# A change to a kernel

A Trainium2 kernel in Tile for eight cores. Each change is traced through the code before it is run; then its result is given, and at the end why.

## The inputs

From the reference program:

~~~python
D_MODEL = 2048
BATCH = 1
SEQ = 256
DEPTH = 1
N_META = 16
GDN_HEADS = 16
GDN_DK = 128
GDN_DV = 128
CONV_K = 4
CHUNK = 64
FOX_HEADS = 16
FOX_DH = 128
Q_BLOCK = 128
D_FF = 4 * D_MODEL
NORM_EPS = 1e-6
GDN_QK = GDN_HEADS * GDN_DK
GDN_V = GDN_HEADS * GDN_DV
GDN_CONV_DIM = 2 * GDN_QK + GDN_V
FOX_W = FOX_HEADS * FOX_DH
IN_SPLITS = (GDN_CONV_DIM, GDN_V, GDN_HEADS, GDN_HEADS, 3 * FOX_W, FOX_HEADS, D_MODEL, D_MODEL)
N_IN = sum(IN_SPLITS)
IN_SPLIT_IDX = tuple(int(i) for i in np.cumsum(IN_SPLITS)[:-1])
kernel_name = "gdn_fox_gated_hybrid_block"
_drawn_inputs = setup_float32
def setup_float32(seed: int = 0) -> dict:
    key = jax.random.key(0)
    ks = jax.random.split(key, 20)
    f32 = jnp.float32
    nrm = lambda k, shape, scale: jax.random.normal(k, shape, f32) * scale
    gain = lambda k, shape: 1.0 + 0.02 * jax.random.normal(k, shape, f32)
    x = nrm(ks[0], (BATCH, SEQ, D_MODEL), 1.0)
    meta_tokens = nrm(ks[1], (N_META, D_MODEL), 1.0)
    mix_norm_g = gain(ks[2], (DEPTH, D_MODEL))
    w_in = nrm(ks[3], (DEPTH, D_MODEL, N_IN), D_MODEL ** -0.5)
    conv_w = nrm(ks[4], (DEPTH, CONV_K, GDN_CONV_DIM), CONV_K ** -0.5)
    a_log = jnp.log(jax.random.uniform(ks[5], (DEPTH, GDN_HEADS), f32, 1.0, 16.0))
    dt = jnp.exp(jax.random.uniform(ks[6], (DEPTH, GDN_HEADS), f32, math.log(1e-3), math.log(1e-1)))
    dt_bias = dt + jnp.log(-jnp.expm1(-dt))
    gdn_norm_g = gain(ks[7], (DEPTH, GDN_DV))
    w_o_gdn = nrm(ks[8], (DEPTH, GDN_V, D_MODEL), GDN_V ** -0.5)
    fox_q_norm_g = gain(ks[9], (DEPTH, FOX_DH))
    fox_k_norm_g = gain(ks[10], (DEPTH, FOX_DH))
    fox_f_bias = jax.random.uniform(ks[11], (DEPTH, FOX_HEADS), f32, 3.0, 6.0)
    w_o_fox = nrm(ks[12], (DEPTH, FOX_W, D_MODEL), FOX_W ** -0.5)
    w_out = nrm(ks[13], (DEPTH, D_MODEL, D_MODEL), D_MODEL ** -0.5)
    mlp_norm_g = gain(ks[14], (DEPTH, D_MODEL))
    w_up = nrm(ks[15], (DEPTH, D_MODEL, D_FF), D_MODEL ** -0.5)
    w_down = nrm(ks[16], (DEPTH, D_FF, D_MODEL), D_FF ** -0.5)
    final_norm_g = gain(ks[17], (D_MODEL,))
    return {"x": x, "meta_tokens": meta_tokens, "mix_norm_g": mix_norm_g, "w_in": w_in,
            "conv_w": conv_w, "a_log": a_log, "dt_bias": dt_bias, "gdn_norm_g": gdn_norm_g,
            "w_o_gdn": w_o_gdn, "fox_q_norm_g": fox_q_norm_g, "fox_k_norm_g": fox_k_norm_g,
            "fox_f_bias": fox_f_bias, "w_o_fox": w_o_fox, "w_out": w_out, "mlp_norm_g": mlp_norm_g,
            "w_up": w_up, "w_down": w_down, "final_norm_g": final_norm_g}
def setup_float32(seed=0):
    import zlib
    import numpy as np
    out = dict(_drawn_inputs(seed))
    spreads = {}
    factors = {'mix_norm_g': 4.657,
     'gdn_norm_g': 8.0,
     'fox_q_norm_g': 8.0,
     'fox_k_norm_g': 8.0,
     'mlp_norm_g': 12.695,
     'final_norm_g': 7.906}
    for name, (base, spread) in spreads.items():
        noise = np.random.default_rng([zlib.crc32(name.encode()), seed]).standard_normal(out[name].shape)
        drawn = base * np.exp(spread * noise) if base else spread * noise
        out[name] = __import__('jax').numpy.asarray(drawn.astype(out[name].dtype))
    for name, factor in factors.items():
        out[name] = (out[name] * factor).astype(out[name].dtype)
    return out
def setup_inputs():
    return {k: jnp.asarray(v).astype(jnp.bfloat16) for k, v in setup_float32(0).items()}
~~~

## The kernel

This version passes the check below.

~~~python
import numpy as np
import ml_dtypes
import concourse.bass as bass
from concourse import mybir
BF = mybir.dt.bfloat16
F32 = mybir.dt.float32
AF = mybir.ActivationFunctionType
OP = mybir.AluOpType
AX = mybir.AxisListType
G8 = [list(range(8))]
ALL = ("core_a", "core_b", "hbm")
EPS = 1e-6
SC = 128.0 ** -0.5
NL = 272
TOK = [(0, 80), (80, 96), (176, 96)]
KW = (176, 272)
def input_shard_spec():
    return {
        "w_o_gdn": (None, None, ALL),
        "w_o_fox": (None, None, ALL),
        "w_out": (None, None, ALL),
        "w_up": (None, None, ALL),
        "w_down": (None, None, ALL),
        "a_log": (None, ALL),
        "dt_bias": (None, ALL),
        "fox_f_bias": (None, ALL),
        "mlp_norm_g": (None, ALL),
        "final_norm_g": (ALL,),
    }
def _consts():
    i = np.arange(128)
    tri = (i[:, None] <= i[None, :]).astype(np.float32)
    ident = np.eye(128, dtype=np.float32)
    strict = (i[:, None] < i[None, :]).astype(np.float32)
    lv = []
    b = 1
    while b < 128:
        r, c = i[:, None] // b, i[None, :] // b
        lv.append(((r % 2 == 1) & (c == r - 1)).astype(np.float32) + ident)
        b *= 2
    q = np.arange(128)
    fm = [np.where(np.arange(w)[None, :] <= q[:, None] + o, 0.0, -1e30) for w, o in zip(KW, (16, 144))]
    bf = [ident, tri, strict, np.ones((128, 128), np.float32), lv[0].T] + lv + fm
    return np.concatenate(bf, 1).astype(ml_dtypes.bfloat16)
def kernel(tc, ins, outs):
    nc = tc.nc
    out = outs[0]
    pid = nc.partition_id()
    cb_d = nc.inline_tensor(_consts(), name="cb_const")
    nc.scalar.preload_act_table_set("natural_log_exp_and_others")
    act, dve, pool, pe = nc.scalar, nc.vector, nc.gpsimd, nc.tensor
    with (
        tc.sbuf_pool(name="sb", bufs=1) as sb,
        tc.sbuf_pool(name="wk", bufs=2) as wk,
        tc.tile_pool(name="psp", bufs=3, space=bass.MemoryType.PSUM) as psp,
        tc.tile_pool(name="psx", bufs=2, space=bass.MemoryType.PSUM) as psx,
        tc.tile_pool(name="psi", bufs=3, space=bass.MemoryType.PSUM) as psi,
    ):
        def T(shape, dt, name, tag=None):
            return sb.tile(shape, dt, name=name, tag=tag or name)
        def W(shape, dt, name, tag=None):
            return wk.tile(shape, dt, name=name, tag=tag or name)
        def PP():
            return psp.tile([128, 512], F32, name="pp", tag="pp")
        def PX():
            return psx.tile([128, 512], F32, name="px", tag="px")
        def PXB():
            return psx.tile([128, 1024], BF, name="pxb", tag="px")
        def PI():
            return psi.tile([128, 512], F32, name="pi", tag="pi")
        def PIB():
            return psi.tile([128, 1024], BF, name="pib", tag="pi")
        def rsqrt(dst, src, scale, mul=1.0):
            act.activation(dst, src, AF.Ln, bias=eps_t[0:src.shape[0], 0:1], scale=scale)
            return act.activation(dst, dst, AF.Exp, scale=-0.5, bias=0.0)
        def dep(late, early):
            tc.add_manual_dep(late.ins, early.ins.name, mybir.DependencyInfo(mybir.DependencyClass.Sync, mybir.DependencyReason.DATA), reason="dma order")
        xt = [T([128, 2048], BF, f"x{i}", t) for i, t in enumerate(("s4a", "s4b", "s4c"))]
        junk = T([128, 2048], BF, "junk", "w_gb")
        CB = 12 * 128 + sum(KW)
        cb = T([128, CB], BF, "cb")
        vecg = T([16, 128], BF, "vecg")
        vec = T([24, 128], BF, "vec")
        vec2 = T([5, 128], BF, "vec2")
        cf = T([128, 384], F32, "cf")
        identf, trif, onesf = (cf[:, 128 * i:128 * i + 128] for i in range(3))
        pool.memset(onesf, 1.0)
        pool.affine_select(out=identf, in_=onesf, pattern=[[-1, 128]], compare_op=OP.is_equal, fill=0.0, base=0, channel_multiplier=1)
        pool.affine_select(out=trif, in_=onesf, pattern=[[1, 128]], compare_op=OP.is_ge, fill=0.0, base=0, channel_multiplier=-1)
        pool.tensor_copy(out=cb[:, 0:128], in_=identf)
        nc.scalar.dma_start(out=vecg[:, :], in_=ins["mix_norm_g"][0].rearrange("(k p) -> k p", p=128))
        nc.sync.dma_start(out=xt[0][16:80, :], in_=ins["x"][0, 0:64, :])
        nc.scalar.dma_start(out=xt[0][0:16, :], in_=ins["meta_tokens"][:, :])
        nc.sync.dma_start(out=xt[1][0:96, :], in_=ins["x"][0, 64:160, :])
        nc.sync.dma_start(out=xt[2][0:96, :], in_=ins["x"][0, 160:256, :])
        ident = cb[:, 0:128]
        tri = cb[:, 128:256]
        strict = cb[:, 256:384]
        onesb = cb[:, 384:512]
        m1T = cb[:, 512:640]
        lvl = [cb[:, 640 + 128 * i:768 + 128 * i] for i in range(7)]
        fm = [cb[:, 1536:1536 + KW[0]], cb[:, 1536 + KW[0]:]]
        w_in = ins["w_in"][0]
        wq = []
        def wdma(out_, in_, lag=3):
            wq.append(nc.sync.dma_start(out=out_, in_=in_))
            if len(wq) > lag:
                dep(wq[-1], wq[-1 - lag])
        def wload(name, col, parts=1):
            t = T([128, 16, 256], BF, name)
            n = 16 // parts
            for a in range(parts):
                wdma(t[:, n * a:n * a + n, :], w_in[n * 128 * a:n * 128 * (a + 1), bass.ds(pid * 256 + col, 256)].rearrange("(k p) c -> p k c", p=128))
            return t
        w_gk = wload("w_gk", 2048, 4)
        nc.sync.dma_start(out=cb[:, 128:512], in_=cb_d[:, 128:512])
        wsf = T([128, 16, 48], BF, "wsf")
        with nc.allow_non_contiguous_dma(reason="per-head columns"):
            nc.sync.dma_start(out=wsf[:, :, 0:32], in_=w_in[:, 8192:8224].rearrange("(k p) c -> p k c", p=128))
            nc.sync.dma_start(out=wsf[:, :, 32:48], in_=w_in[:, 14368:14384].rearrange("(k p) c -> p k c", p=128))
        for s in range(3):
            pool.dma_start(
                out=vec[8 * s:8 + 8 * s, :],
                in_=ins["conv_w"][0][:, bass.ds(pid * 256 + 2048 * s, 256)].rearrange("t (h d) -> t h d", h=2))
        sml = T([128, 6], BF, "sml")
        for i, nme in enumerate(("a_log", "dt_bias", "fox_f_bias")):
            pool.dma_start(out=sml[:, 2 * i:2 * i + 2], in_=ins[nme][0:1, :].to_broadcast([128, 2]))
        for i, nme in enumerate(("gdn_norm_g", "fox_q_norm_g", "fox_k_norm_g")):
            pool.dma_start(out=vec2[i:i + 1, :], in_=ins[nme][0:1, :])
        pool.dma_start(out=vec2[3:5, :], in_=ins["mlp_norm_g"][0].rearrange("(k p) -> k p", p=128))
        w_gv = wload("w_gv", 4096, 4)
        nc.sync.dma_start(out=cb[:, 512:], in_=cb_d[:, 512:])
        w_gq = wload("w_gq", 0, 4)
        w_z = wload("w_z", 6144)
        w_fk = wload("w_fk", 8224 + 2048)
        w_fq = wload("w_fq", 8224)
        w_fv = wload("w_fv", 8224 + 4096)
        xown = T([128, 2, 256], BF, "xown")
        nc.sync.dma_start(out=xown[:], in_=ins["x"][0][:, bass.ds(pid * 256, 256)].rearrange("(t p) c -> p t c", p=128))
        eps_t = T([128, 1], F32, "eps_t")
        dve.memset(eps_t[:], EPS)
        warm = T([128, 400], BF, "warm", "w_ga")
        dve.memset(warm[:], 0.0)
        pw_ = PP()
        def spin(n):
            for _ in range(n):
                pe.matmul(pw_[:, 0:272], lhsT=warm[:, 0:128], rhs=warm[:, 128:400], start=True, stop=True)
        spin(17)
        pgm = PXB()
        pe.transpose(pgm[:, 0:16], vecg[:, :], ident[0:16, 0:16])
        gmix = T([128, 16], F32, "gmix")
        dve.tensor_copy(out=gmix[:], in_=pgm[:, 0:16])
        xTt = [T([128, 8, NL], BF, f"xT{i}") for i in range(2)]
        def xT(k, lo, hi):
            return xTt[k // 8][:, k % 8, lo:hi]
        gk_ps = [PP(), PP()]
        for ti, ((o, n), x_) in enumerate(zip(TOK, xt)):
            for a in range(2):
                pt = PIB()
                for k in range(8):
                    tr_i = pe.transpose(pt[:, n * k:n * k + n], x_[0:n, 1024 * a + 128 * k:1024 * a + 128 * k + 128], ident[0:n, 0:n])
                if ti == 0:
                    with tc.issue_after(tr_i.ins):
                        spin(3)
                xt_i = dve.tensor_tensor(
                    out=xTt[a][:, :, o:o + n], in0=pt[:, 0:8 * n].rearrange("p (k t) -> p k t", k=8),
                    in1=gmix[:, 8 * a:8 * a + 8].unsqueeze(2).to_broadcast([128, 8, n]), op=OP.mult)
        for ti, (o, n) in enumerate(TOK[0:2]):
            for a in range(4):
                for h in range(2):
                    for k in range(4 * a, 4 * a + 4):
                        gk_i = pe.matmul(gk_ps[h][:, o:o + n], lhsT=w_gk[:, k, 128 * h:128 * h + 128], rhs=xT(k, o, o + n), start=k == 0, stop=k == 15)
        ss = T([128, 3], F32, "ss")
        dve.memset(ss[:], 1.0)
        for i in range(3):
            n = TOK[i][1]
            act.activation(junk[0:n, :], xt[i][0:n, :], AF.Square, accum_out=ss[0:n, i:i + 1])
        rs = T([128, 3], F32, "rs")
        rs_i = rsqrt(rs[:], ss[:], 1.0 / 2048)
        prs = PX()
        for i, (o, n) in enumerate(TOK):
            with tc.issue_after(gk_i.ins):
                prs_i = pe.transpose(prs[:, o:o + n], rs[0:n, i:i + 1].to_broadcast([n, 128]), identf[0:n, 0:n])
        rsr = T([128, NL], F32, "rsr")
        dve.tensor_copy(out=rsr[:], in_=prs[:, 0:NL])
        for ti, (o, n) in enumerate(TOK[2:3]):
            for a in range(4):
                for h in range(2):
                    for k in range(4 * a, 4 * a + 4):
                        gk_i = pe.matmul(gk_ps[h][:, o:o + n], lhsT=w_gk[:, k, 128 * h:128 * h + 128], rhs=xT(k, o, o + n), start=k == 0, stop=k == 15)
        w_ga = wload("w_ga", 14384)
        w_gb = wload("w_gb", 16432)
        pv = PXB()
        pe.transpose(pv[:, 0:24], vec[:, :], ident[0:24, 0:24])
        vT = T([128, 24], F32, "vT")
        dve.tensor_copy(out=vT[:], in_=pv[:, 0:24])
        wsm = T([128, 16, 6], BF, "wsm")
        for j in range(3):
            with tc.issue_after(xt_i.ins):
                dve.tensor_copy(out=wsm[:, :, 2 * j:2 * j + 2], in_=wsf[:, :, bass.ds(pid * 2 + 16 * j, 2)])
        diag = T([128, 24, 128], BF, "diag", "w_d2")
        for s in (1, 2, 0):
            (dve if s == 1 else pool).tensor_tensor(
                out=diag[:, 8 * s:8 * s + 8, :], in0=ident.unsqueeze(1).to_broadcast([128, 8, 128]),
                in1=vT[:, 8 * s:8 * s + 8].unsqueeze(2).to_broadcast([128, 8, 128]), op=OP.mult)
        def proj(wt, h, lo=0):
            p = PP()
            n = NL - lo
            for k in range(16):
                pl = pe.matmul(p[:, 0:n], lhsT=wt[:, k, 128 * h:128 * h + 128], rhs=xT(k, lo, NL), start=k == 0, stop=k == 15)
            last_mm[0] = pl
            return p
        last_mm = [None]
        def sig_inv(dst, src):
            n = src.shape[1]
            e = W([128, 512], F32, "sge")
            dve.tensor_scalar(out=e[:, 0:n], in0=src, scalar1=-40.0, scalar2=None, op0=OP.max)
            act.activation(e[:, 0:n], e[:, 0:n], AF.Exp, scale=-1.0)
            act.activation(e[:, 0:n], e[:, 0:n], AF.Ln, bias=1.0)
            act.activation(dst, e[:, 0:n], AF.Exp, scale=-1.0)
        def conv_raw(ps, s):
            raw = W([128, NL + 3], BF, "raw", "raw" if s != 0 else "sge")
            pool.memset(raw[:, 0:3], 0.0)
            dve.tensor_tensor(out=raw[:, 3:], in0=ps[:, 0:NL], in1=rsr[:], op=OP.mult)
            return raw
        def conv_silu(raws, s):
            pcs, out_ = [], []
            for h in range(2):
                pc = PP()
                for t in range(4):
                    pe.matmul(pc[:, 0:NL], lhsT=diag[:, 8 * s + 2 * t + h, :], rhs=raws[h][:, t:t + NL], start=t == 0, stop=t == 3)
                pcs.append(pc)
            for h in range(2):
                e = W([128, NL], F32, "cv")
                dve.tensor_scalar(out=e[:], in0=pcs[h][:, 0:NL], scalar1=-40.0, scalar2=None, op0=OP.max)
                act.activation(e[:], e[:], AF.Exp, scale=-1.0)
                act.activation(e[:], e[:], AF.Ln, bias=1.0)
                sg = W([128, NL], BF, "sgb")
                act.activation(sg[:], e[:], AF.Exp, scale=-1.0)
                c = W([128, NL], BF, "cvb") if s != 2 else T([128, NL], BF, f"vTt{h}")
                dve.tensor_tensor(out=c[:], in0=pcs[h][:, 0:NL], in1=sg[:], op=OP.mult)
                out_.append((c, sg))
            return out_
        def colnorm(dst, t, scale, w, extra=None):
            sq = W([128, NL], BF, "sq")
            act.activation(sq[:, 0:w], t, AF.Square)
            pn_ = PX()
            pe.matmul(pn_[:, 0:w], lhsT=onesb, rhs=sq[:, 0:w], start=True, stop=True)
            rsqrt(dst, pn_[:, 0:w], scale)
        kT, qT, qd, knat, vnat = {}, {}, {}, {}, {}
        def to_nat(src, i, scale_ap, nm):
            o, n = TOK[i]
            pt = PXB()
            pe.transpose(pt[0:n, 0:128], src[:, o:o + n], ident)
            t = T([128, 128], BF, nm)
            if scale_ap is None:
                dve.tensor_copy(out=t[0:n, :], in_=pt[0:n, 0:128])
            else:
                act.activation(t[0:n, :], pt[0:n, 0:128], AF.Copy, scale=scale_ap)
            return t
        XTf = {}
        def inverse_all():
            aps, X, XTh = [], [None] * 3, [None] * 3
            for i, (o, n) in enumerate(TOK):
                ap = T([128, 2, 128], BF, f"apT{i}")
                for h in range(2):
                    pg = PI()
                    pe.matmul(pg[0:n, 0:n], lhsT=kT[h][:, o:o + n], rhs=kT[h][:, o:o + n], start=True, stop=True)
                    dve.scalar_tensor_tensor(out=ap[0:n, h, 0:n], in0=pg[0:n, 0:n], scalar=nbeta[0:n, i, h:h + 1], in1=DTs[i, h][0:n, 0:n], op0=OP.mult, op1=OP.mult)
                dve.tensor_tensor(out=ap[0:n, :, 0:n], in0=ap[0:n, :, 0:n], in1=ident[0:n, 0:n].unsqueeze(1).to_broadcast([n, 2, n]), op=OP.add)
                aps.append(ap)
            for L in range(7):
                Qs = []
                for i, (o, n) in enumerate(TOK):
                    pq = PI()
                    for h in range(2):
                        pe.matmul(pq[0:n, 128 * h:128 * h + n], lhsT=aps[i][0:n, h, 0:n], rhs=ident[0:n, 0:n] if L == 0 else X[i](h), start=True, stop=True)
                    Q = W([128, 2, n], BF, f"Q{i}")
                    pqv = pq[:, 0:256].rearrange("p (h c) -> p h c", h=2)
                    dve.tensor_tensor(out=Q[0:n, :, 0:n], in0=pqv[0:n, :, 0:n], in1=lvl[L][0:n, 0:n].unsqueeze(1).to_broadcast([n, 2, n]), op=OP.mult)
                    Qs.append(Q)
                for i, (o, n) in enumerate(TOK):
                    Q = Qs[i]
                    if L == 0:
                        XT = T([128, 2, 128], BF, f"xt0_{i}")
                        dve.tensor_tensor(out=XT[0:n, :, 0:n], in0=aps[i][0:n, :, 0:n], in1=m1T[0:n, 0:n].unsqueeze(1).to_broadcast([n, 2, n]), op=OP.mult)
                        X[i] = lambda h, Q=Q, n=n: Q[0:n, h, 0:n]
                        XTh[i] = lambda h, XT=XT, n=n: XT[0:n, h, 0:n]
                        continue
                    last = L == 6
                    px = PI()
                    pxv = px[:, :].rearrange("p (h t c) -> p h t c", h=2, t=2)
                    for h in range(2):
                        if not last:
                            pe.matmul(pxv[0:n, h, 0, 0:n], lhsT=XTh[i](h), rhs=Q[0:n, h, 0:n], start=True, stop=True)
                        pe.matmul(pxv[0:n, h, 1, 0:n], lhsT=Q[0:n, h, 0:n], rhs=XTh[i](h), start=True, stop=True)
                    if last:
                        XF = T([128, 2, 128], BF, f"xtf{i}")
                        act.activation(XF[0:n, :, 0:n], pxv[0:n, :, 1, 0:n], AF.Copy)
                        XTf[i] = XF
                    else:
                        XN = W([128, 2, 2, n], BF, f"XN{i}")
                        act.activation(XN[0:n, :, :, 0:n], pxv[0:n, :, :, 0:n], AF.Copy)
                        X[i] = lambda h, XN=XN, n=n: XN[0:n, h, 0, 0:n]
                        XTh[i] = lambda h, XN=XN, n=n: XN[0:n, h, 1, 0:n]
        ps = gk_ps
        nat = T([128, 3, 6], F32, "nat")
        dve.memset(nat[:], 0.0)
        pnt = PI()
        for k in range(16):
            nat_i = pe.matmul(pnt[0:6, 0:NL], lhsT=wsm[:, k, :], rhs=xT(k, 0, NL), start=k == 0, stop=k == 15)
        natT = T([6, NL], F32, "natT")
        dve.tensor_tensor(out=natT[:], in0=pnt[0:6, 0:NL], in1=rsr[0:6, :], op=OP.mult)
        pnn = PI()
        for i, (o, n) in enumerate(TOK):
            pe.transpose(pnn[0:n, 6 * i:6 * i + 6], natT[:, o:o + n], identf[0:6, 0:6])
        for i, (o, n) in enumerate(TOK):
            dve.tensor_copy(out=nat[0:n, i, :], in_=pnn[0:n, 6 * i:6 * i + 6])
        raws = [conv_raw(ps[h], 1) for h in range(2)]
        pv0 = proj(w_gv, 0)
        cs_ = conv_silu(raws, 1)
        cof = T([128, 4], F32, "cof")
        dve.memset(cof[:], -1.0)
        dep(act.activation(cof[:, 0:2], sml[:, 0:2], AF.Exp), rs_i)
        dve.tensor_scalar(out=cof[:, 0:2], in0=cof[:, 0:2], scalar1=-1.0, scalar2=None, op0=OP.mult)
        beta = T([128, 3, 2], F32, "beta")
        act.activation(beta[:], nat[:, :, 0:2], AF.Exp, scale=-1.0)
        dve.tensor_scalar(out=beta[:], in0=beta[:], scalar1=1.0, scalar2=None, op0=OP.add)
        dve.reciprocal(out=beta[:], in_=beta[:])
        nbeta = T([128, 3, 2], F32, "nbeta")
        dve.tensor_scalar(out=nbeta[:], in0=beta[:], scalar1=-1.0, scalar2=None, op0=OP.mult)
        sx = T([128, 3, 4], F32, "sx")
        dve.tensor_tensor(out=sx[:], in0=nat[:, :, 2:6], in1=sml[:, 2:6].unsqueeze(1).to_broadcast([128, 3, 4]), op=OP.add)
        dve.tensor_scalar(out=sx[:, :, 2:4], in0=sx[:, :, 2:4], scalar1=-1.0, scalar2=None, op0=OP.mult)
        sp = T([128, 3, 4], F32, "sp")
        act.activation(sp[:], sx[:], AF.Abs)
        act.activation(sp[:], sp[:], AF.Exp, scale=-1.0)
        act.activation(sp[:], sp[:], AF.Ln, bias=1.0)
        dve.scalar_tensor_tensor(out=sp[:], in0=sx[:], scalar=0.0, in1=sp[:], op0=OP.max, op1=OP.add)
        gl = T([128, 3, 4], F32, "gl")
        dve.tensor_tensor(out=gl[:], in0=sp[:], in1=cof[:].unsqueeze(1).to_broadcast([128, 3, 4]), op=OP.mult)
        cs = T([128, 3, 4], F32, "cs")
        for i, (o, n) in enumerate(TOK):
            pc = PI()
            pe.matmul(pc[0:n, 0:4], lhsT=trif[0:n, 0:n], rhs=gl[0:n, i, :], start=True, stop=i == 0)
            for j in range(i):
                m = TOK[j][1]
                pe.matmul(pc[0:n, 2:4], lhsT=onesf[0:m, 0:n], rhs=gl[0:m, j, 2:4], start=False, stop=j == i - 1)
            dve.tensor_copy(out=cs[0:n, i, :], in_=pc[0:n, 0:4])
        grow, fbias = [], []
        for h in range(2):
            pr = PI()
            for i, (o, n) in enumerate(TOK):
                pe.transpose(pr[:, o:o + n], cs[0:n, i, h:h + 1].to_broadcast([n, 128]), identf[0:n, 0:n])
            g_ = T([128, NL], F32, f"grow{h}")
            act.activation(g_[:], pr[:, 0:NL], AF.Copy)
            grow.append(g_)
        DTi, DTs = {}, {}
        for i, (o, n) in enumerate(TOK):
            d = W([128, 2, 128], F32, "dtmp")
            db = W([128, 2, 128], BF, "dtmb")
            for h in range(2):
                dve.tensor_scalar(out=d[0:n, h, 0:n], in0=grow[h][0:n, o:o + n], scalar1=cs[0:n, i, h:h + 1], scalar2=0.0, op0=OP.subtract, op1=OP.min)
            act.activation(db[0:n, :, 0:n], d[0:n, :, 0:n], AF.Exp)
            for D, mk, nme in ((DTs, strict, "dts"), (DTi, tri, "dti")):
                t = T([128, 2, 128], BF, f"{nme}{i}")
                dve.tensor_tensor(out=t[0:n, :, 0:n], in0=db[0:n, :, 0:n], in1=mk[0:n, 0:n].unsqueeze(1).to_broadcast([n, 2, n]), op=OP.mult)
                for h in range(2):
                    D[i, h] = t[:, h, :]
        for h, (c, sg) in enumerate(cs_):
            colnorm(sg[:], c[:], 1.0, NL)
            t = T([128, NL], BF, f"kT{h}")
            dve.tensor_tensor(out=t[:], in0=c[:], in1=sg[:], op=OP.mult)
            kT[h] = t
        inverse_all()
        ecs = T([128, 3, 2], F32, "ecs")
        necs = T([128, 3, 2], F32, "necs")
        kds = T([128, 3, 2], F32, "kds")
        egl = T([128, 3, 2], F32, "egl")
        for i, (o, n) in enumerate(TOK):
            act.activation(ecs[0:n, i, :], cs[0:n, i, 0:2], AF.Exp)
            dve.tensor_scalar(out=necs[0:n, i, :], in0=ecs[0:n, i, :], scalar1=-1.0, scalar2=None, op0=OP.mult)
            for h in range(2):
                last = grow[h][:, o + n - 1:o + n]
                act.activation(kds[0:n, i, h:h + 1], cs[0:n, i, h:h + 1], AF.Exp, scale=-1.0, bias=last[0:n])
                act.activation(egl[:, i, h:h + 1], last, AF.Exp)
        egrow = []
        for h in range(2):
            e_ = T([128, NL], F32, f"egrow{h}")
            act.activation(e_[:], grow[h][:], AF.Exp)
            egrow.append(e_)
        for i in range(2):
            for h in range(2):
                knat[i, h] = to_nat(kT[h], i, kds[0:TOK[i][1], i, h:h + 1], f"knat{i}{h}")
        pv1 = proj(w_gv, 1)
        rv = [conv_raw(pv0, 2), conv_raw(pv1, 2)]
        rq = [conv_raw(proj(w_gq, h), 0) for h in range(2)]
        fkt = []
        for h in range(2):
            p = proj(w_fk, h)
            t = W([128, NL], F32, "ft")
            dve.tensor_tensor(out=t[:], in0=p[:, 0:NL], in1=rsr[:], op=OP.mult)
            fkt.append(t)
        cs_ = conv_silu(rv, 2)
        for i in range(3):
            for h in range(2):
                vnat[i, h] = to_nat(cs_[h][0], i, None, f"vnat{i}{h}")
        QK = {}
        cs_ = conv_silu(rq, 0)
        for h, (c, sg) in enumerate(cs_):
            colnorm(sg[:], c[:], 1.0, NL)
            t = T([128, NL], BF, f"qT{h}")
            dve.scalar_tensor_tensor(out=t[:], in0=c[:], scalar=SC, in1=sg[:], op0=OP.mult, op1=OP.mult)
            qT[h] = t
            d = T([128, NL], BF, f"qd{h}")
            pool.tensor_tensor(out=d[:], in0=t[:], in1=egrow[h][:], op=OP.mult)
            qd[h] = d
        for i, (o, n) in enumerate(TOK):
            for h in range(2):
                pg = PX()
                pe.matmul(pg[0:n, 0:n], lhsT=kT[h][:, o:o + n], rhs=qT[h][:, o:o + n], start=True, stop=True)
                qk = T([128, 128], BF, f"qk{i}{h}")
                dve.tensor_tensor(out=qk[0:n, 0:n], in0=pg[0:n, 0:n], in1=DTi[i, h][0:n, 0:n], op=OP.mult)
                QK[i, h] = qk
        def oload(nme, tags, cols=256, kt=16):
            src = ins[nme][0].rearrange("(k p) c -> p k c", p=128)
            n = kt // len(tags)
            ts = []
            for i, tg in enumerate(tags):
                t = T([128, n, cols], BF, f"w_{nme}{i}", tg)
                for a in range(4):
                    sl = slice(n * a // 4, n * (a + 1) // 4)
                    wdma(t[:, sl, :], src[:, n * i + n * a // 4:n * i + n * (a + 1) // 4, :], 3)
                ts.append(t)
            return ts
        (w_oa,) = oload("w_o_gdn", ["w_gk"])
        (w_ob,) = oload("w_o_fox", ["w_gv"])
        (w_ou,) = oload("w_out", ["w_gq"])
        w_up = oload("w_up", ["w_z", "w_fk", "w_fq", "w_fv"], 1024, 16)
        w_dn = []
        wd_src = ins["w_down"][0].rearrange("(r j p) c -> p r j c", r=8, p=128)
        for g, tg in enumerate(("w_ga", "w_gb", "w_d2", "w_gk")):
            t = T([128, 2, 8, 256], BF, f"w_dn{g}", tg)
            for a in range(4):
                wdma(t[:, a // 2, 4 * (a % 2):4 * (a % 2) + 4, :], wd_src[:, 4 * (a % 2):4 * (a % 2) + 4, 2 * g + a // 2, :], 2)
            w_dn.append(t)
        fg = T([128, 256], BF, "fg")
        pool.dma_start(out=fg[:], in_=ins["final_norm_g"][:].unsqueeze(0).to_broadcast([128, 256]))
        pv = PXB()
        pe.transpose(pv[:, 0:5], vec2[:, :], ident[0:5, 0:5])
        vT2 = T([128, 5], F32, "vT2")
        dve.tensor_copy(out=vT2[:], in_=pv[:, 0:5])
        ggdn = vT2[:, 0:1]
        gqk = T([128, 1], F32, "gqk")
        dve.tensor_scalar(out=gqk[:], in0=vT2[:, 1:2], scalar1=vT2[:, 2:3], scalar2=SC, op0=OP.mult, op1=OP.mult)
        gmlp = vT2[:, 3:5]
        def proj2(wt):
            p = PP()
            for m in range(2):
                for k in range(16):
                    pe.matmul(p[:, 256 * m:256 * m + 256], lhsT=wt[:, k, 128 * m:128 * m + 128], rhs=xT(k, 16, NL), start=k == 0, stop=k == 15)
            t = W([128, 512], F32, "ft2")
            dve.tensor_tensor(
                out=t[:].rearrange("p (m t) -> p m t", m=2), in0=p[:, :].rearrange("p (m t) -> p m t", m=2),
                in1=rsr[:, 16:].unsqueeze(1).to_broadcast([128, 2, 256]), op=OP.mult)
            return t
        nstream = [0]
        def gather(src, dst, pat):
            nstream[0] += 1
            with tc.collective(replica_groups=G8, shared_outs=[dst], sems=1, stream=f"s{nstream[0] % 2}") as cc:
                (rc,) = cc.sems
                inc = cc.remote_dma_broadcast_einops(dst, src, remote_sem=rc, repeat=pat)
                cc.wait_inc(rc, inc, acquire=[dst])
        def agather(src, name, tag):
            d = T([128, 8, 2, 128], BF, name, tag)
            gather(src, d[:], "R p h t -> S p R h t")
            return d
        S, Sf = {}, {}
        po = PI()
        pov = po[:, :].rearrange("p (h t) -> p h t", h=2)
        yaA = []
        def gdn_out(t):
            sl = slice(128 * t, 128 * t + 128)
            sq = W([128, 2, 128], BF, "osq")
            act.activation(sq[:], pov[:, :, sl], AF.Square)
            pn_ = PI()
            pe.matmul(pn_[:, 0:256], lhsT=onesb, rhs=sq[:].rearrange("p h t -> p (h t)"), start=True, stop=True)
            r = W([128, 2, 128], F32, "orr", "fr")
            rsqrt(r[:].rearrange("p h t -> p (h t)"), pn_[:, 0:256], 1.0 / 128)
            dve.tensor_tensor(out=r[:], in0=r[:], in1=zv[:, :, sl], op=OP.mult)
            y = T([128, 2, 128], BF, f"ya{t}")
            dve.tensor_tensor(out=y[:], in0=pov[:, :, sl], in1=r[:], op=OP.mult)
            yaA.append(agather(y[:], f"yaA{t}", f"yaA{t}"))
        for i, (o, n) in enumerate(TOK):
            lo = max(o, 16)
            if i > 0:
                pk = PI()
            pw = PI()
            vns = []
            for h in range(2):
                if i == 0:
                    r = vnat[0, h]
                else:
                    pe.matmul(pk[0:n, 128 * h:128 * h + 128], lhsT=kT[h][:, o:o + n], rhs=S[h][:], start=True, stop=True)
                    r = W([128, 128], BF, f"r{h}")
                    dve.scalar_tensor_tensor(out=r[0:n, :], in0=pk[0:n, 128 * h:128 * h + 128], scalar=necs[0:n, i, h:h + 1], in1=vnat[i, h][0:n, :], op0=OP.mult, op1=OP.add)
                pe.matmul(pw[0:n, 128 * h:128 * h + 128], lhsT=XTf[i][0:n, h, 0:n], rhs=r[0:n, :], start=True, stop=True)
                vn = W([128, 128], BF, f"vn{h}")
                act.activation(vn[0:n, :], pw[0:n, 128 * h:128 * h + 128], AF.Copy, scale=beta[0:n, i, h:h + 1])
                vns.append(vn)
            if i < 2:
                pS = PI()
                for h in range(2):
                    ps_ = pS[:, 128 * h:128 * h + 128]
                    pe.matmul(ps_, lhsT=knat[i, h][0:n, :], rhs=vns[h][0:n, :], start=True, stop=True)
            for h in range(2):
                oc = pov[:, h, lo - 16:o + n - 16]
                if i > 0:
                    pe.matmul(oc, lhsT=S[h][:], rhs=qd[h][:, lo:o + n], start=True, stop=False)
                pe.matmul(oc, lhsT=vns[h][0:n, :], rhs=QK[i, h][0:n, lo - o:n], start=i == 0, stop=True)
            if i < 2:
                for h in range(2):
                    ps_ = pS[:, 128 * h:128 * h + 128]
                    Sb = T([128, 128], BF, f"Sb{i}{h}")
                    if i == 0:
                        dve.tensor_copy(out=Sb[:], in_=ps_)
                        Sn = T([128, 128], F32, f"S{i}{h}")
                        act.activation(Sn[:], ps_, AF.Copy)
                        Sf[h] = Sn
                    else:
                        dve.scalar_tensor_tensor(out=Sb[:], in0=Sf[h][:], scalar=egl[:, i, h:h + 1], in1=ps_, op0=OP.mult, op1=OP.add)
                    S[h] = Sb
        for h in range(2):
            pr = PX()
            for i, (o, n) in enumerate(TOK):
                pe.transpose(pr[:, o:o + n], cs[0:n, i, 2 + h:3 + h].to_broadcast([n, 128]), identf[0:n, 0:n])
            fb = []
            for q, w in enumerate(KW):
                f_ = T([128, w], F32, f"fbias{h}{q}")
                dve.tensor_tensor(out=f_[:], in0=fm[q], in1=pr[:, 0:w], op=OP.subtract)
                fb.append(f_)
            fbias.append(fb)
        fkT, fqT, fv = {}, {}, {}
        for nm, wt in (("k", w_fk), ("q", w_fq)):
            for h in range(2):
                lo = 0 if nm == "k" else 16
                n = NL - lo
                if nm == "k":
                    t = fkt[h]
                else:
                    p = proj(wt, h, lo)
                    t = W([128, NL], F32, "ft")
                    dve.tensor_tensor(out=t[:, 0:n], in0=p[:, 0:n], in1=rsr[:, lo:], op=OP.mult)
                r = W([128, NL], F32, "fr")
                colnorm(r[:, 0:n], t[:, 0:n], 1.0 / 128, n)
                d = T([128, NL], BF, f"f{nm}T{h}")
                if nm == "k":
                    dve.tensor_tensor(out=d[:, 0:n], in0=t[:, 0:n], in1=r[:, 0:n], op=OP.mult)
                    fkT[h] = d
                else:
                    dve.scalar_tensor_tensor(out=d[:, 0:n], in0=t[:, 0:n], scalar=gqk[:, 0:1], in1=r[:, 0:n], op0=OP.mult, op1=OP.mult)
                    fqT[h] = d
        t = proj2(w_z)
        zs = T([128, 512], F32, "zs", "s4a")
        sig_inv(zs[:], t[:])
        dve.scalar_tensor_tensor(out=zs[:], in0=t[:], scalar=ggdn, in1=zs[:], op0=OP.mult, op1=OP.mult)
        zv = zs[:].rearrange("p (h t) -> p h t", h=2)
        gdn_out(0)
        gdn_out(1)
        Ps = {}
        for q in range(2):
            w = KW[q]
            for h in range(2):
                psc = PX()
                pe.matmul(psc[:, 0:w], lhsT=fqT[h][:, 128 * q:128 * q + 128], rhs=fkT[h][:, 0:w], start=True, stop=True)
                s = W([128, 272], F32, "sc", "sc")
                mx = W([128, 1], F32, "mx")
                dve.tensor_tensor_reduce(out=s[:, 0:w], in0=psc[:, 0:w], in1=fbias[h][q][:], scale=1.0, scalar=-3e38, op0=OP.add, op1=OP.max, accum_out=mx[:])
                dve.tensor_scalar(out=mx[:], in0=mx[:], scalar1=-1.0, scalar2=None, op0=OP.mult)
                sm = W([128, 1], F32, "sm")
                P = T([128, 272], BF, f"P{q}{h}")
                act.activation(P[:, 0:w], s[:, 0:w], AF.Exp, bias=mx[:, 0:1], accum_out=sm[:])
                dve.reciprocal(out=sm[:], in_=sm[:])
                dve.tensor_scalar(out=P[:, 0:w], in0=P[:, 0:w], scalar1=sm[:, 0:1], scalar2=None, op0=OP.mult)
                Ps[q, h] = P
        for h in range(2):
            p = proj(w_fv, h)
            t = W([128, NL], BF, "fvt", "raw")
            dve.tensor_tensor(out=t[:], in0=p[:, 0:NL], in1=rsr[:], op=OP.mult)
            for i in range(3):
                fv[i, h] = to_nat(t, i, None, f"fv{i}{h}")
        sgt = {nm: T([128, 2, 2, 128], F32, f"gate{nm}", tg) for nm, tg in (("a", "s4b"), ("b", "s4c"))}
        def gate(nm, wt, t):
            p = PP()
            lo = 16 + 128 * t
            for m in range(2):
                for k in range(16):
                    pe.matmul(p[:, 128 * m:128 * m + 128], lhsT=wt[:, k, 128 * m:128 * m + 128], rhs=xT(k, lo, lo + 128), start=k == 0, stop=k == 15)
            g_ = W([128, 256], F32, "ft2")
            dve.tensor_tensor(
                out=g_[:].rearrange("p (m t) -> p m t", m=2), in0=p[:, 0:256].rearrange("p (m t) -> p m t", m=2),
                in1=rsr[:, lo:lo + 128].unsqueeze(1).to_broadcast([128, 2, 128]), op=OP.mult)
            sig_inv(sgt[nm][:, t].rearrange("p m t -> p (m t)"), g_[:])
        def bank(p):
            return p[:, 0:256].rearrange("p (m t) -> p m t", m=2)
        def oproj(wt, act_t, first=None):
            p = PP()
            for m in range(2):
                for k in range(16):
                    olast[0] = pe.matmul(p[:, 128 * m:128 * m + 128], lhsT=wt[:, k, 128 * m:128 * m + 128], rhs=act_t[:, k // 2, k % 2, :], start=k == 0, stop=k == 15)
            ofirst[0] = olast[0]
            return p
        mixA, hgA, hTs = [], [], []
        sq_ = T([128, 2], F32, "hss")
        hn = T([128, 2, 256], BF, "hn")
        ofirst, olast, mixa = [None], [None], {}
        def mix_a(t):
            p = oproj(w_oa, yaA[t])
            a_ = W([128, 2, 128], F32, "mixa", "fr")
            dve.tensor_tensor(out=a_[:], in0=bank(p), in1=sgt["a"][:, t], op=OP.mult)
            mixa[t] = a_
        def mix_b(t):
            p = oproj(w_ob, ybA[t])
            b_ = W([128, 2, 128], F32, "mixb", "ft")
            dve.tensor_tensor(out=b_[:], in0=bank(p), in1=sgt["b"][:, t], op=OP.mult)
            mix = T([128, 2, 128], BF, f"mix{t}")
            dve.tensor_tensor(out=mix[:], in0=b_[:], in1=mixa[t][:], op=OP.add)
            mixA.append(agather(mix[:], f"mixA{t}", f"yaA{t}"))
        gate("a", w_ga, 0)
        gate("b", w_gb, 0)
        yb = [T([128, 2, 128], BF, f"yb{t}") for t in range(2)]
        ybA = []
        for q in range(2):
            for h in range(2):
                pt = PXB()
                PT = W([128, 3, 128], BF, "PT")
                for i in range(q + 2):
                    o, n = TOK[i]
                    pe.transpose(pt[0:n, 128 * i:128 * i + 128], Ps[q, h][:, o:o + n], ident)
                for i in range(q + 2):
                    n = TOK[i][1]
                    act.activation(PT[0:n, i, :], pt[0:n, 128 * i:128 * i + 128], AF.Copy)
                py = PX()
                for i in range(q + 2):
                    n = TOK[i][1]
                    pv_i = pe.matmul(py[:, 0:128], lhsT=fv[i, h][0:n, :], rhs=PT[0:n, i, :], start=i == 0, stop=i == q + 1)
                dve.tensor_copy(out=yb[q][:, h, :], in_=py[:, 0:128])
            ybA.append(agather(yb[q][:], f"ybA{q}", f"ybA{q}"))
            if q == 0:
                gate("a", w_ga, 1)
                with tc.issue_after(pv_i.ins):
                    mix_a(0)
        def wout(t):
            p = PP()
            for m in range(2):
                pm = p[:, 128 * m:128 * m + 128]
                pe.matmul(pm, lhsT=xown[:, t, 128 * m:128 * m + 128], rhs=ident, start=True, stop=False)
                for k in range(16):
                    olast[0] = pe.matmul(pm, lhsT=w_ou[:, k, 128 * m:128 * m + 128], rhs=mixA[t][:, k // 2, k % 2, :], start=False, stop=k == 15)
            hg = T([128, 2, 128], BF, f"hg{t}")
            dve.tensor_tensor(out=hg[:], in0=bank(p), in1=gmlp.unsqueeze(2).to_broadcast([128, 2, 128]), op=OP.mult)
            hgA.append(agather(hg[:], f"hgA{t}", f"xT{t}"))
            hT = T([128, 2, 128], BF, f"hT{t}")
            dve.tensor_copy(out=hT[:], in_=bank(p))
            hq = T([128, 2, 128], BF, f"hq{t}")
            act.activation(hq[:], bank(p), AF.Square)
            hTs.append((hT, hq))
        mix_b(0)
        with tc.issue_after(ofirst[0].ins):
            gate("b", w_gb, 1)
            mix_a(1)
        with tc.issue_after(olast[0].ins):
            wout(0)
        with tc.issue_after(olast[0].ins):
            mix_b(1)
        rs2 = T([128, 2], F32, "rs2")
        def residual(after):
            for t, (hT, hq) in enumerate(hTs):
                with tc.issue_after(after.ins):
                    pss = PX()
                    for m in range(2):
                        pe.matmul(pss[:, 0:1], lhsT=hq[:, m, :], rhs=onesb[:, 0:1], start=m == 0, stop=m == 1)
                    pt = PXB()
                    for m in range(2):
                        pe.transpose(pt[:, 128 * m:128 * m + 128], hT[:, m, :], ident)
                dve.tensor_copy(out=sq_[:, t:t + 1], in_=pss[:, 0:1])
                dve.tensor_copy(out=hn[:, t, :], in_=pt[:, 0:256])
            sqA = T([128, 8, 2], F32, "sqA")
            gather(sq_[:], sqA[:], "R p t -> S p R t")
            dve.reduce_sum(out=rs2[:], in_=sqA[:].rearrange("p r t -> p t r"), axis=AX.X)
            act.activation(rs2[:], rs2[:], AF.Ln, bias=eps_t[:, 0:1], scale=1.0 / 2048)
            act.activation(rs2[:], rs2[:], AF.Exp, scale=-1.0)
        hA = {}
        hpair = []
        htag = ("s4b", "s4c", "ybA0", "ybA1")
        for t in range(2):
            for g in range(4):
                if t == 0 and g == 2:
                    with tc.issue_after(up_i.ins):
                        wout(1)
                if t == 0 and g % 2 == 0:
                    hpair.append(T([128, 2, 8, 2, 128], BF, f"hpair{g // 2}", ("w_gv", "w_gq")[g // 2]))
                p = PP()
                for j in range(2):
                    c = 256 * g + 128 * j
                    for k in range(16):
                        up_i = pe.matmul(p[:, 128 * j:128 * j + 128], lhsT=w_up[k // 4][:, k % 4, c:c + 128], rhs=hgA[t][:, k // 2, k % 2, :], start=k == 0, stop=k == 15)
                rl = W([128, 256], F32, "relu", "cv")
                act.activation(rl[:], p[:, 0:256], AF.Relu)
                hd = T([128, 2, 128], BF, f"hid{t}{g}")
                dve.tensor_tensor(out=hd[:].rearrange("p j t -> p (j t)"), in0=rl[:], in1=rl[:], op=OP.mult)
                d = hpair[g // 2][:, g % 2] if t == 0 else T([128, 8, 2, 128], BF, f"hA{t}{g}", htag[g])[:]
                gather(hd[:], d, "R p h t -> S p R h t")
                hA[t, g] = d
                if t == 1 and g == 0:
                    residual(up_i)
        import contextlib
        ot_d, ot_a = [], []
        def behind(ins):
            return tc.issue_after(ins[-1].ins) if ins else contextlib.nullcontext()
        for t, nh in ((0, 1), (1, 2)):
            w = 256 // nh
            fr = W([128, 2], F32, "frs")
            yA = T([128, nh, 8, w + 2], BF, f"yA{t}", ("w_z", "w_fk")[t])
            for c in range(nh):
                p = PP()
                sl = slice(w * c, w * c + w)
                with tc.issue_after(up_i.ins):
                    for g in range(4):
                        for a in range(2):
                            for r in range(8):
                                dn_i = pe.matmul(p[:, 0:w], lhsT=hA[t, g][:, r, a, :], rhs=w_dn[g][:, a, r, sl], start=g + a + r == 0, stop=g == 3 and a == 1 and r == 7)
                up_i = dn_i
                f = W([128, 256], F32, "fin", "cv")
                yo = T([128, w + 2], BF, f"yo{t}{c}")
                fs = W([128, 256], F32, "fsq", "sc")
                fa = W([128, 1], F32, "fsa")
                late = c == 1
                with behind(ot_d if late else []):
                    dve.scalar_tensor_tensor(out=f[:, 0:w], in0=p[:, 0:w], scalar=rs2[:, t:t + 1], in1=hn[:, t, sl], op0=OP.mult, op1=OP.add)
                with behind(ot_a if late else []):
                    act.activation(fs[:, 0:w], f[:, 0:w], AF.Square, accum_out=fa[:])
                dve.tensor_tensor(out=yo[:, 0:w], in0=f[:, 0:w], in1=fg[:, sl], op=OP.mult)
                dve.tensor_copy(out=yo[:, w:w + 1], in_=fa[:])
                dve.tensor_tensor(out=yo[:, w + 1:w + 2], in0=fa[:], in1=yo[:, w:w + 1], op=OP.subtract)
                gather(yo[:], yA[:, c], "R p n -> S p R n")
                rd_i = dve.reduce_sum(out=fr[:, c:c + 1], in_=yA[:, c, :, w:w + 2], axis=AX.XY)
                if t == 1:
                    ot_d.append(rd_i)
            if nh == 2:
                dve.tensor_tensor(out=fr[:, 0:1], in0=fr[:, 0:1], in1=fr[:, 1:2], op=OP.add)
            rsqrt(fr[:, 0:1], fr[:, 0:1], 1.0 / 2048)
            ot = T([128, 8, nh, w], BF, f"ot{t}", ("w_gv", "w_fv")[t])
            ov = out[0, 128 * t:128 * t + 128, :].rearrange("p (r n) -> p r n", r=8)
            yv = yA[:].rearrange("p c r n -> p r c n")
            ot_d.append(dve.tensor_scalar(out=ot[:, 0:6], in0=yv[:, 0:6, :, 0:w], scalar1=fr[:, 0:1], scalar2=None, op0=OP.mult))
            ot_a.append(act.activation(ot[:, 6:8], yv[:, 6:8, :, 0:w], AF.Copy, scale=fr[:, 0:1]))
            nc.sync.dma_start(out=ov[:, 0:6, :], in_=ot[:, 0:6].rearrange("p r c n -> p r (c n)"))
            nc.scalar.dma_start(out=ov[:, 6:8, :], in_=ot[:, 6:8].rearrange("p r c n -> p r (c n)"))
~~~

## The check

Each version is built for the chip and then run in the instruction-level simulator with its race detector on. The run must end, and the outputs must be finite and agree with the reference within bounds. A version can fail by a data race, a semaphore race, a deadlock, NaN or inf, wrong values, a read of memory that it has not written, or a refusal by the build. The simulator fills memory that was never written with NaN and refuses most reads of bytes that still belong to an earlier tile. Tile gives a tile its slot at its first write; tiles of one tag take their slots in the order in which the code first writes them, while other ready work may be reordered; a deadlock over slots is found when the kernel is built.

## Change 1, to the kernel above

~~~diff
--- before.py
+++ after.py
@@ -433,6 +433,8 @@
                     wdma(t[:, sl, :], src[:, n * i + n * a // 4:n * i + n * (a + 1) // 4, :], 3)
                 ts.append(t)
             return ts
+        PTb = T([128, 2, 2, 3, 128], BF, "PTb", "w_d2")
+        pool.memset(PTb[0:1, 0, 0, 0, 0:2], 0.0)
         (w_oa,) = oload("w_o_gdn", ["w_gk"])
         (w_ob,) = oload("w_o_fox", ["w_gv"])
         (w_ou,) = oload("w_out", ["w_gq"])
@@ -587,20 +589,31 @@
             p = proj(w_fv, h)
             t = W([128, NL], BF, "fvt", "raw")
             dve.tensor_tensor(out=t[:], in0=p[:, 0:NL], in1=rsr[:], op=OP.mult)
-            for i in range(3):
-                fv[i, h] = to_nat(t, i, None, f"fv{i}{h}")
+            pt = PXB()
+            for i, (o, n) in enumerate(TOK):
+                pe.transpose(pt[0:96, 128 * i:128 * i + 128], t[:, o:o + 96], ident)
+            fv[h] = T([128, 3, 128], BF, f"fvn{h}")
+            act.activation(fv[h][0:96].rearrange("p i c -> p (i c)"), pt[0:96, 0:384], AF.Copy)
+        import contextlib
+        def behind(ins):
+            return tc.issue_after(ins[-1].ins) if ins else contextlib.nullcontext()
         sgt = {nm: T([128, 2, 2, 128], F32, f"gate{nm}", tg) for nm, tg in (("a", "s4b"), ("b", "s4c"))}
-        def gate(nm, wt, t):
+        def gate(nm, wt, t, after=None, mid=None):
             p = PP()
             lo = 16 + 128 * t
+            first = None
             for m in range(2):
-                for k in range(16):
-                    pe.matmul(p[:, 128 * m:128 * m + 128], lhsT=wt[:, k, 128 * m:128 * m + 128], rhs=xT(k, lo, lo + 128), start=k == 0, stop=k == 15)
+                with behind([mid_i] if m == 1 and mid is not None else ([after] if after is not None else [])):
+                    for k in range(16):
+                        gt_i = pe.matmul(p[:, 128 * m:128 * m + 128], lhsT=wt[:, k, 128 * m:128 * m + 128], rhs=xT(k, lo, lo + 128), start=k == 0, stop=k == 15)
+                if m == 0 and mid is not None:
+                    mid_i = mid(gt_i)
             g_ = W([128, 256], F32, "ft2")
             dve.tensor_tensor(
                 out=g_[:].rearrange("p (m t) -> p m t", m=2), in0=p[:, 0:256].rearrange("p (m t) -> p m t", m=2),
                 in1=rsr[:, lo:lo + 128].unsqueeze(1).to_broadcast([128, 2, 128]), op=OP.mult)
             sig_inv(sgt[nm][:, t].rearrange("p m t -> p (m t)"), g_[:])
+            return gt_i
         def bank(p):
             return p[:, 0:256].rearrange("p (m t) -> p m t", m=2)
         def oproj(wt, act_t, first=None):
@@ -630,26 +643,34 @@
         gate("b", w_gb, 0)
         yb = [T([128, 2, 128], BF, f"yb{t}") for t in range(2)]
         ybA = []
-        for q in range(2):
-            for h in range(2):
-                pt = PXB()
-                PT = W([128, 3, 128], BF, "PT")
+        def att_t(q):
+            pt = PXB()
+            pv_ = pt[:, 0:768].rearrange("p (h i c) -> p h i c", h=2, i=3)
+            for h in range(2):
                 for i in range(q + 2):
-                    o, n = TOK[i]
-                    pe.transpose(pt[0:n, 128 * i:128 * i + 128], Ps[q, h][:, o:o + n], ident)
+                    o = TOK[i][0]
+                    t_i = pe.transpose(pv_[0:96, h, i, :], Ps[q, h][:, o:o + 96], ident)
+            dve.tensor_copy(out=PTb[0:96, q, :, 0:q + 2, :], in_=pv_[0:96, :, 0:q + 2, :])
+            return t_i
+        def att_v(q):
+            py = PX()
+            for h in range(2):
                 for i in range(q + 2):
                     n = TOK[i][1]
-                    act.activation(PT[0:n, i, :], pt[0:n, 128 * i:128 * i + 128], AF.Copy)
-                py = PX()
-                for i in range(q + 2):
-                    n = TOK[i][1]
-                    pv_i = pe.matmul(py[:, 0:128], lhsT=fv[i, h][0:n, :], rhs=PT[0:n, i, :], start=i == 0, stop=i == q + 1)
-                dve.tensor_copy(out=yb[q][:, h, :], in_=py[:, 0:128])
+                    v_i = pe.matmul(py[:, 128 * h:128 * h + 128], lhsT=fv[h][0:n, i, :], rhs=PTb[0:n, q, h, i, :], start=i == 0, stop=i == q + 1)
+            dve.tensor_copy(out=yb[q][:], in_=bank(py))
             ybA.append(agather(yb[q][:], f"ybA{q}", f"ybA{q}"))
-            if q == 0:
-                gate("a", w_ga, 1)
-                with tc.issue_after(pv_i.ins):
-                    mix_a(0)
+            return v_i
+        def mid(after):
+            with tc.issue_after(after.ins):
+                att_v(0)
+                return att_t(1)
+        t0_i = att_t(0)
+        a1_i = gate("a", w_ga, 1, after=t0_i, mid=mid)
+        with tc.issue_after(a1_i.ins):
+            v1_i = att_v(1)
+        with tc.issue_after(v1_i.ins):
+            mix_a(0)
         def wout(t):
             p = PP()
             for m in range(2):
@@ -714,10 +735,7 @@
                 hA[t, g] = d
                 if t == 1 and g == 0:
                     residual(up_i)
-        import contextlib
         ot_d, ot_a = [], []
-        def behind(ins):
-            return tc.issue_after(ins[-1].ins) if ins else contextlib.nullcontext()
         for t, nh in ((0, 1), (1, 2)):
             w = 256 // nh
             fr = W([128, 2], F32, "frs")
~~~

### Trace

1. Hunks in order.
 - H1: adds tile `PTb` [128,2,2,3,128] bf16 in pool `sb`, tag `w_d2`, and a Pool memset of two elements, ahead of the `oload` calls.
 - H2: `fv` becomes one tile per head, `fvn{h}` [128,3,128], filled by three transposes into one `px` bank and one ScalarE copy. `behind` moves up. `gate` gains `after` and `mid` and returns its last matmul.
 - H3: attention is split into `att_t(q)` (transposes plus one VectorE copy into `PTb`) and `att_v(q)` (matmuls, copy, gather). These are interleaved with `gate("a", w_ga, 1)`; `mix_a(0)` moves behind `att_v(1)`. The `PT` tag disappears.
 - H4: the old place of `behind` is deleted.

2. H1, size. `PTb` holds 2*2*3*128*2 = 3072 bytes per partition. Tag `w_d2` already covers `diag` (24*128*2 = 6144) and `w_dn2` (2*8*256*2 = 8192), so the slot does not grow. The `PT` slots vanish, and six 256-byte `fv` tiles become two of 768 bytes. Space goes down.

3. H1, slot order with `bufs=1`. The tag's first writes run: `diag` (the three multiplies), `PTb` (`pool.memset(PTb[0:1, 0, 0, 0, 0:2], 0.0)`), then `w_dn[2]` in the loop `("w_ga", "w_gb", "w_d2", "w_gk")`. Is `diag` finished before the memset in the code? Its readers are the three `conv_silu` calls; the last, `conv_silu(rq, 0)`, stands above the `QK` loop. The memset waits for those PE matmuls, and none of them needs `PTb` or a later Pool instruction: `raw` memsets and the `diag` build come earlier. No cycle there.

4. H1, the harder half: `w_dn[2]` is written in the code before the real uses of `PTb`, which come in `att_t` and `att_v`. Can the DMA take the slot too early, or wait for ever? A tile's release depends on all its accessors, wherever they are traced. `w_dn[0]` on tag `w_ga` likewise stands before `gate("a", w_ga, 0)` reads the old tile. So `w_dn[2]` waits for the last `att_v(1)` matmul.

5. Does anything `att_v(1)` needs sit behind that DMA? The `wdma` dependencies point only to earlier entries: `dep(wq[-1], wq[-1 - lag])`. After `w_dn[2]` come `w_dn[3]`, whose slot waits on `w_oa` through `mix_a(1)`, and the output DMAs. `w_oa`, `w_ob`, `w_ou` and `w_up` precede it. `att_v(1)` needs `Ps`, `fv`, `PTb` and PE order behind gate a, which reads `w_ga` and `xT`; all are loaded earlier. `w_dn[0]` already waits for gate a and `w_dn[1]` for gate b, so the extra wait closes no cycle.

6. H2, `fv`. `t[:, o:o + 96]` for o = 0, 80, 176 gives 0:96, 80:176, 176:272 of a 272-wide tile: in bounds. Outputs are `pt[0:96, 0:128]`, `128:256`, `256:384`, within the 2 KiB bank of `PXB`. Every byte of `pt[0:96, 0:384]` is written before `act.activation` reads it. Block 0 carries 16 extra rows (tokens 80..95 again). Would they be counted twice? `att_v` uses `fv[h][0:n, i, :]` with n = 80 for i = 0, so no. The Trainium skill's PSUM page says paired 2-byte transpose writes land correctly when runs are even and start on 4-byte boundaries; runs of 128 at 256-byte offsets satisfy that.

7. Names. `fv[h]` is read only in `att_v`; no `fv[i, h]` remains. `pv_i` had its last use in the removed loop. `behind` is defined before `gate` and stays visible to the final loop. `bank` is defined before `att_v` is called.

8. `gate` by hand. The two calls with t = 0 and `gate("b", w_gb, 1)` have `after=None, mid=None`: both trips get `behind([])`, a null context. The call for a, t = 1: m = 0 runs sixteen matmuls behind `t0_i`; then `mid_i = mid(gt_i)` traces `att_v(0)` and `att_t(1)` behind the last of them and returns the last transpose; m = 1 runs behind `mid_i`. `mid_i` is bound before it is read. PE edges: att_t(0), gate m=0, att_v(0) and att_t(1), gate m=1, att_v(1), `mix_a(0)`: all forward in trace order.

9. Bank of `gate`'s `p`: the m = 1 `start=True` clears the bits of the bank while m = 0 is already stopped; intervening matmuls write `px` banks. Data in columns 0:128 stay. Closed.

10. `att_t`. q = 0: sources 0:96 and 80:176 of `P`, written up to `KW[0]` = 176. q = 1 adds 176:272, written up to 272. Destinations `pv_[0:96, h, i, :]` use element 384h+128i, at most 767 of 1024. The copy reads `pv_[0:96, :, 0:q + 2, :]`: for q = 0 the unwritten i = 2 blocks are left out. Its output has the same shape, [96,2,q+2,128]; VectorE may read bf16 from PSUM. One PSUM input, SBUF output: legal.

11. `att_v`. The reads `PTb[0:n, q, h, i, :]`, i < q+2, n at most 96, were all written by that q's copy. The memset's two elements are overwritten by q = 0's copy, a write-after-write ordered by Tile. In `py`, the h = 0 accumulation ends with `stop` before h = 1's `start` clears the bank's bits; groups are sequential and column-disjoint, so the two are never open at once in the bank, the case the same skill page warns of. `bank(py)` reads columns 0:256, both heads written.

12. `px` slots, two of them: first writes in code order are pt(0), py(0), pt(1), py(1). pt(1) needs pt(0) freed by the VectorE copy into `PTb`; py(1) needs one slot freed, that of py(0) by the `yb` copy or that of pt(1) by its copy into `PTb`. PE edges give that same order, so no later tile holds a slot an earlier one needs. While this happens gate a keeps one of three `pp` slots; `mid` takes none.

13. Gathers. Order stays yaA0, yaA1, ybA0, ybA1, mixA0 and so on, so the `nstream % 2` streams are unchanged. `ybA0`'s gather now lies inside an `issue_after` on a PE instruction; edges apply only to PE work and ready signals are exempt. Each of `yb[0]` and `yb[1]` is one write by one copy before its gather.

14. `mix_a(0)` moves behind `att_v(1)`. `mix_b(0)` still follows it and finds `mixa[0]`; `ofirst` is reset in `mix_b(0)` before use. The `fr`, `ft` and `ft2` tiles keep code order.

15. Weighing: no fault was found. The riskiest new access is `PTb` sharing `w_d2` with `w_dn[2]`, whose load is traced before `PTb`'s real use. The early `pool.memset(PTb[...])` fixes the first-write order, and the release waits for all of `att_v(1)`. The doubled 16 rows are cut by `[0:n]`. The forecast is a pass, the leftover doubt lying in slot scheduling.

Verdict before the run: it passes the check (chance of passing: 88 in 100).

### Result

The version passed the check.

## Why change 1 passed

A near version deadlocked:

~~~text
concourse.bass_interp.DeadlockException: Deadlock detected!
Tile w_dn0_1117 (needed by I-1118, InstDMACopy from kernel.py::106) is waiting for a slot of tag 'w_ga' of pool 'sb' (bufs=1); all of that tag's slots are held by w_ga_382.
If the tiles on a line above must be live at the same time, raise bufs= for their tag or give some of them another tag.
Core 0, ins I-1120, InstDMACopy from kernel.py::106 deadlocked waiting for instruction I-1118, InstDMACopy from kernel.py::106 to complete in instruction I-1120
Core 0, ins I-1121, InstDMACopy from kernel.py::106 deadlocked waiting for instruction I-1119, InstDMACopy from kernel.py::106 to complete in instruction I-1121
[cut]
~~~

From that version to this one:

~~~diff
--- before.py
+++ after.py
@@ -435,4 +435,5 @@
             return ts
         PTb = T([128, 2, 2, 3, 128], BF, "PTb", "w_d2")
+        pool.memset(PTb[0:1, 0, 0, 0, 0:2], 0.0)
         (w_oa,) = oload("w_o_gdn", ["w_gk"])
         (w_ob,) = oload("w_o_fox", ["w_gv"])
~~~

`PTb` shares tag `w_d2`, with one slot, with `diag` before it and `w_dn2` after it. The place that could break is the order of first writes: the `w_dn` loop's `wdma` into `w_d2` is written far above `att_t(0)`, whose copy into `PTb` is otherwise that tile's first write.

`pool.memset(PTb[0:1, 0, 0, 0, 0:2], 0.0)` puts `PTb`'s first write above the `w_dn` loop, after `diag`'s last reader in `conv_silu(rq, 0)`. `w_dn2` then takes the slot only when `att_v(1)` has finished, and nothing `att_v(1)` needs stands behind that DMA.

The near version differs only in lacking this memset. There `w_dn2` comes before `PTb` in `w_d2`, so the attention copy can have the slot only after `w_dn2` has had it, and `w_dn2` would keep it until the down-projection, which itself depends on attention through `ybA` and `mix_b`. In this run `w_dn2` does not get that far: through `dep(wq[-1], wq[-1 - lag])` its loads stand behind those of `w_dn0`, a chain whose first links are printed as I-1120 waiting for I-1118 and I-1121 for I-1119. The printed lines name `w_dn0` waiting for `w_ga`, not `w_d2`; the rest is cut. By the code that wait is a link of the same ring: `w_ga` is last read by `gate("a", w_ga, 1)`, whose m = 1 matmuls stand behind `att_t(1)`. `att_t(1)` needs a `px` slot after `pt(0)`, which only the copy into `PTb` frees, and `py(0)`, whose matmuls read `PTb`. So with `PTb` blocked, gate a never ends, `w_ga` is never freed, and the loads ahead of `w_dn2` never run. The deciding rule, slot at first write in code order per tag, comes from the check's statement.

On a chip. No chip run of this version is shown, and a pass in the simulator leaves that open.

The trace in hindsight. The forecast was right. Steps 3 to 5 decided it: the first-write order `diag`, `PTb`, `w_dn2`, the release after all of `PTb`'s accessors, and the absence of a cycle. Step 15 named the memset as the line that fixes this order. No step's conclusion is false, but step 12 gives one wrong reason: no PE edge puts `py(0)` before `pt(1)`, since `att_v(0)` and `att_t(1)` both stand behind the same gate matmul; the first-write order of the tag `px` does. Step 4's release rule rests on the Tile description rather than on a printed line. The pass settles the doubt left in step 15 over slot scheduling, since a deadlock over slots is found when the kernel is built.

To carry over. When a new tile joins a one-slot tag whose later tile is loaded by a prefetch written above the new tile's real use, check that its first write stands above that prefetch, and that nothing its readers need waits for the prefetch.
